# Start-up reordered: opening loads of x, parameters and first weight unit split and requeued, with the matching waits and the idle products on the engines

A Trainium2 kernel in raw Bass, reviewed for correctness before it was run.

## The reference

~~~python
import math
import jax, jax.numpy as jnp
from jax import lax
import numpy as np
D_MODEL = 1024
BATCH = 1
SEQ = 512
DEPTH = 2
HEAD_DIM = 64
N_DIFF = 4
DIFF_V = 2 * HEAD_DIM
N_FOX = 8
N_SB = 8
N_BRANCH = 3
D_FF = 2816
Q_BLOCK = 128
EPS = 1e-6
SUBLN_EPS = 1e-5
A_QK = N_DIFF * 2 * HEAD_DIM
W_A = N_DIFF * DIFF_V
W_B = N_FOX * HEAD_DIM
W_C = N_SB * HEAD_DIM
IN_SIZES = (A_QK, A_QK, W_A, W_B, W_B, W_B, N_FOX, W_C, W_C, W_C, N_BRANCH * D_MODEL)
N_IN = 9 * 512 + N_FOX + N_BRANCH * D_MODEL
kernel_name = "hybrid_diff_fox_stickbreak_macaron"
def _rmsnorm(x, g, eps=EPS):
    x32 = x.astype(jnp.float32)
    y = x32 * lax.rsqrt(jnp.mean(x32 * x32, axis=-1, keepdims=True) + eps)
    return (y * g.astype(jnp.float32)).astype(x.dtype)
def _swiglu(x, w1, w3, w2):
    return (jax.nn.silu(x @ w1) * (x @ w3)) @ w2
def _alibi_slopes(n_heads):
    return jnp.asarray([2.0 ** (-8.0 * (h + 1) / n_heads) for h in range(n_heads)], jnp.float32)
def _sweep(block_fn, seq):
    out = lax.map(block_fn, jnp.arange(seq // Q_BLOCK))
    nb, b, h, qb, e = out.shape
    return out.transpose(1, 0, 3, 2, 4).reshape(b, nb * qb, h * e)
def _diff_attention(q, k, v, lq1, lk1, lq2, lk2, subln_g, lam_init):
    b, s = q.shape[:2]
    q = q.reshape(b, s, N_DIFF, 2, HEAD_DIM)
    k = k.reshape(b, s, N_DIFF, 2, HEAD_DIM)
    v = v.reshape(b, s, N_DIFF, DIFF_V)
    f32 = jnp.float32
    lam = (jnp.exp(jnp.sum(lq1.astype(f32) * lk1.astype(f32)))
           - jnp.exp(jnp.sum(lq2.astype(f32) * lk2.astype(f32))) + lam_init)
    slopes = _alibi_slopes(N_DIFF)[:, None, None, None]
    scale = 1.0 / math.sqrt(HEAD_DIM)
    key_pos = jnp.arange(s)
    def block(i):
        qb = lax.dynamic_slice_in_dim(q, i * Q_BLOCK, Q_BLOCK, axis=1)
        dist = (i * Q_BLOCK + jnp.arange(Q_BLOCK))[:, None] - key_pos[None, :]
        logits = (jnp.einsum('bqhcd,bkhcd->bhcqk', qb, k).astype(f32) * scale
                  - slopes * dist.astype(f32))
        logits = jnp.where(dist >= 0, logits, -jnp.inf)
        p = jax.nn.softmax(logits, axis=-1)
        attn = p[:, :, 0] - lam * p[:, :, 1]
        return jnp.einsum('bhqk,bkhe->bhqe', attn.astype(v.dtype), v)
    o = _sweep(block, s).reshape(b, s, N_DIFF, DIFF_V)
    o = _rmsnorm(o, subln_g, SUBLN_EPS) * (1.0 - lam_init)
    return o.reshape(b, s, W_A)
def _forgetting_attention(q, k, v, f_logit, f_bias):
    b, s = q.shape[:2]
    q = q.reshape(b, s, N_FOX, HEAD_DIM)
    k = k.reshape(b, s, N_FOX, HEAD_DIM)
    v = v.reshape(b, s, N_FOX, HEAD_DIM)
    f32 = jnp.float32
    log_f = jax.nn.log_sigmoid(f_logit.astype(f32) + f_bias.astype(f32))
    c = jnp.cumsum(log_f, axis=1).transpose(0, 2, 1)
    scale = 1.0 / math.sqrt(HEAD_DIM)
    key_pos = jnp.arange(s)
    def block(i):
        qb = lax.dynamic_slice_in_dim(q, i * Q_BLOCK, Q_BLOCK, axis=1)
        cq = lax.dynamic_slice_in_dim(c, i * Q_BLOCK, Q_BLOCK, axis=2)
        dist = (i * Q_BLOCK + jnp.arange(Q_BLOCK))[:, None] - key_pos[None, :]
        logits = (jnp.einsum('bqhd,bkhd->bhqk', qb, k).astype(f32) * scale
                  + cq[..., :, None] - c[..., None, :])
        logits = jnp.where(dist >= 0, logits, -jnp.inf)
        p = jax.nn.softmax(logits, axis=-1)
        return jnp.einsum('bhqk,bkhe->bhqe', p.astype(v.dtype), v)
    return _sweep(block, s)
def _stick_breaking_attention(q, k, v):
    b, s = q.shape[:2]
    q = q.reshape(b, s, N_SB, HEAD_DIM)
    k = k.reshape(b, s, N_SB, HEAD_DIM)
    v = v.reshape(b, s, N_SB, HEAD_DIM)
    f32 = jnp.float32
    scale = 1.0 / math.sqrt(HEAD_DIM)
    key_pos = jnp.arange(s)
    def block(i):
        qb = lax.dynamic_slice_in_dim(q, i * Q_BLOCK, Q_BLOCK, axis=1)
        dist = (i * Q_BLOCK + jnp.arange(Q_BLOCK))[:, None] - key_pos[None, :]
        strict = dist > 0
        z = jnp.einsum('bqhd,bkhd->bhqk', qb, k).astype(f32) * scale
        log_keep = jnp.where(strict, jax.nn.log_sigmoid(-z), 0.0)
        later = lax.cumsum(log_keep, axis=3, reverse=True) - log_keep
        w = jnp.where(strict, jnp.exp(jax.nn.log_sigmoid(z) + later), 0.0)
        return jnp.einsum('bhqk,bkhe->bhqe', w.astype(v.dtype), v)
    return _sweep(block, s)
def setup_inputs(seed: int = 0) -> dict:
    key = jax.random.key(seed)
    ks = jax.random.split(key, 24)
    f32 = jnp.float32
    def nrm(k, shape, fan_in):
        return jax.random.normal(k, shape, f32) * fan_in ** -0.5
    def gain(k, shape):
        return 1.0 + 0.05 * jax.random.normal(k, shape, f32)
    return {
        "x": jax.random.normal(ks[0], (BATCH, SEQ, D_MODEL), f32),
        "ffn1_norm": gain(ks[1], (DEPTH, D_MODEL)),
        "ffn1_w1": nrm(ks[2], (DEPTH, D_MODEL, D_FF), D_MODEL),
        "ffn1_w3": nrm(ks[3], (DEPTH, D_MODEL, D_FF), D_MODEL),
        "ffn1_w2": nrm(ks[4], (DEPTH, D_FF, D_MODEL), D_FF),
        "mix_norm": gain(ks[5], (DEPTH, D_MODEL)),
        "w_in": nrm(ks[6], (DEPTH, D_MODEL, N_IN), D_MODEL),
        "forget_bias": jax.random.uniform(ks[7], (DEPTH, N_FOX), f32, 1.0, 4.0),
        "diff_lq1": 0.1 * jax.random.normal(ks[8], (DEPTH, HEAD_DIM), f32),
        "diff_lk1": 0.1 * jax.random.normal(ks[9], (DEPTH, HEAD_DIM), f32),
        "diff_lq2": 0.1 * jax.random.normal(ks[10], (DEPTH, HEAD_DIM), f32),
        "diff_lk2": 0.1 * jax.random.normal(ks[11], (DEPTH, HEAD_DIM), f32),
        "diff_subln": gain(ks[12], (DEPTH, DIFF_V)),
        "proj_a": nrm(ks[13], (DEPTH, W_A, D_MODEL), W_A),
        "proj_b": nrm(ks[14], (DEPTH, W_B, D_MODEL), W_B),
        "proj_c": nrm(ks[15], (DEPTH, W_C, D_MODEL), W_C),
        "w_out": nrm(ks[16], (DEPTH, D_MODEL, D_MODEL), D_MODEL),
        "ffn2_norm": gain(ks[17], (DEPTH, D_MODEL)),
        "ffn2_w1": nrm(ks[18], (DEPTH, D_MODEL, D_FF), D_MODEL),
        "ffn2_w3": nrm(ks[19], (DEPTH, D_MODEL, D_FF), D_MODEL),
        "ffn2_w2": nrm(ks[20], (DEPTH, D_FF, D_MODEL), D_FF),
        "final_norm": gain(ks[21], (D_MODEL,)),
    }
def reference(x, ffn1_norm, ffn1_w1, ffn1_w3, ffn1_w2, mix_norm, w_in, forget_bias,
              diff_lq1, diff_lk1, diff_lq2, diff_lk2, diff_subln, proj_a, proj_b, proj_c,
              w_out, ffn2_norm, ffn2_w1, ffn2_w3, ffn2_w2, final_norm):
    split_idx = np.cumsum(IN_SIZES)[:-1].tolist()
    h = x
    b, s, _ = x.shape
    for l in range(DEPTH):
        h = h + 0.5 * _swiglu(_rmsnorm(h, ffn1_norm[l]), ffn1_w1[l], ffn1_w3[l], ffn1_w2[l])
        u = _rmsnorm(h, mix_norm[l])
        z = u @ w_in[l]
        (a_q, a_k, a_v, b_q, b_k, b_v, b_f, c_q, c_k, c_v, g) = jnp.split(z, split_idx, axis=-1)
        lam_init = 0.8 - 0.6 * math.exp(-0.3 * l)
        o_a = _diff_attention(a_q, a_k, a_v, diff_lq1[l], diff_lk1[l], diff_lq2[l],
                              diff_lk2[l], diff_subln[l], lam_init)
        o_b = _forgetting_attention(b_q, b_k, b_v, b_f, forget_bias[l])
        o_c = _stick_breaking_attention(c_q, c_k, c_v)
        gates = jax.nn.sigmoid(g.reshape(b, s, N_BRANCH, D_MODEL))
        m = (gates[:, :, 0] * (o_a @ proj_a[l])
             + gates[:, :, 1] * (o_b @ proj_b[l])
             + gates[:, :, 2] * (o_c @ proj_c[l]))
        h = h + m @ w_out[l]
        h = h + 0.5 * _swiglu(_rmsnorm(h, ffn2_norm[l]), ffn2_w1[l], ffn2_w3[l], ffn2_w2[l])
    return _rmsnorm(h, final_norm)
_drawn_inputs = setup_inputs
def setup_inputs(seed=0):
    import zlib
    import numpy as np
    out = dict(_drawn_inputs(seed))
    spreads = {}
    factors = {'diff_lq1': 3.531, 'diff_lk2': 3.203}
    for name, (base, spread) in spreads.items():
        noise = np.random.default_rng([zlib.crc32(name.encode()), seed]).standard_normal(out[name].shape)
        drawn = base * np.exp(spread * noise) if base else spread * noise
        out[name] = __import__('jax').numpy.asarray(drawn.astype(out[name].dtype))
    for name, factor in factors.items():
        out[name] = (out[name] * factor).astype(out[name].dtype)
    return out
~~~

## The kernel before

This version passed the check below.

Parts that the change does not touch are left out, as marked.

~~~python
from contextlib import ExitStack, contextmanager
import math
import numpy as np
import concourse.bass as bass
from concourse import mybir
F32 = mybir.dt.float32
F32R = mybir.dt.float32r
BF16 = mybir.dt.bfloat16
F16 = mybir.dt.float16
ACT = mybir.ActivationFunctionType
ALU = mybir.AluOpType
AX_X = mybir.AxisListType.X
P = 128
D_MODEL, SEQ, DEPTH, D_FF = 1024, 512, 2, 2816
HEAD = 64
N_DIFF, N_FOX, N_SB = 4, 8, 8
EPS, SUBLN_EPS = 1e-6, 1e-5
ND = D_MODEL // P
NF = D_FF // P
NQ = SEQ // P
NT = 4
SCALE = 1.0 / math.sqrt(HEAD)
LN_EXP = "natural_log_exp_and_others"
NEG = -1.0e30
FAR = 3.0e38
UNIT = 8
SLOTS = 3
QK_TILES = 18
RAWS = SLOTS + 1
UP_UNITS = 2 * NF
W2_UNITS = 3
DOWN_UNITS = W2_UNITS * ND
PAIR_UNITS = 2 * W2_UNITS
FFN_UNITS = UP_UNITS + DOWN_UNITS
HEAD_UNITS = 9
TAIL_UNITS = 9
MIXER_UNITS = HEAD_UNITS * NT + TAIL_UNITS * ND // 2 + ND
LAYER_UNITS = 2 * FFN_UNITS + MIXER_UNITS
N_UNITS = DEPTH * LAYER_UNITS
PLAIN = 3
HALF = SEQ // 2
PIECES = 7
assert UP_UNITS % RAWS == 0 and 2 * PLAIN % SLOTS == 0 and MIXER_UNITS % SLOTS == 2
Q_OFF = [P * (NQ * (NQ + 1) - (i + 1) * (i + 2)) // 2 for i in range(NQ)]
K_OFF = [P * (j * NQ - j * (j - 1) // 2) for j in range(NQ)]
TRI = P * NQ * (NQ + 1) // 2
PT_OFF, PT_SIZE = K_OFF, TRI
V_COLS = 3 * 2 * SEQ
GAINS = 3 * DEPTH + 1
P_GAIN = 0
P_SUBLN = P_GAIN + GAINS * ND
P_FB = P_SUBLN + DEPTH
P_WF = P_FB + DEPTH
P_LAM = P_WF + DEPTH * ND * N_FOX
P_END = P_LAM + 4 * DEPTH
C_IDENT, C_ONES, C_SEL = 0, P, 2 * P
C_MASK = C_SEL + N_FOX + N_DIFF
C_EPS = C_MASK + 4
C_END = C_EPS + 2
R_CAUSAL, R_BEFORE, R_ONES, ROUNDED = 0, 1, 2, 3
MASK_ZEROS = P + 2
TAIL_ORDER = (1, 2, 0)
LATE = tuple(range(PLAIN, NF, 2))
GROUPS = (LATE[:4], LATE[4:8])
PLAIN_DOWN = (0, 1, *range(2, NF - 2, 2), *LATE[8:-1], NF - 2, NF - 1)
N_PLAIN = len(PLAIN_DOWN)
FIRST_PLACE = 3 * UNIT // 4
LAST_SLOT = 3
LAST_PLACES = (6, 0, 1, 2, 3, 0, 1)
LAST_RIGHT = 2
LEFT_FIRST, LEFT_AHEAD = 4, 5
assert N_PLAIN + 2 * 4 == NF and 2 * N_PLAIN == 3 * UNIT + 4
LANDINGS = tuple(DEPTH * (2 * (UP_UNITS // RAWS + DOWN_UNITS // RAWS) + HEAD_UNITS * NT // SLOTS + TAIL_UNITS // SLOTS
                              + (TAIL_UNITS * (ND // 2 - 1) + RAWS - 1 - k) // RAWS + (ND + SLOTS - 1 - k) // SLOTS)
                 for k in range(SLOTS))
ALIBI_L, ALIBI_R = 4 * N_FOX, 5 * N_FOX
STORES = (0, 2, 4, 6, 8)
ROW_BANKS = (3, 0, 1, 5)
IDLE_PRODUCTS = 14
def lam_init(layer):
    return 0.8 - 0.6 * math.exp(-0.3 * layer)
class Steps:
    def __init__(self):
        self.n = 0
    def next(self, n=1):
        self.n += n
        return self.n
class Counts:
    def __init__(self, eng, sems):
        self.eng = eng
        self.reg, self.more, self.base = {}, {}, {}
        for s in sems:
            self.reg[s] = eng.alloc_register(f"count_{len(self.reg)}_{eng.engine}".replace(".", "_"))
            eng.reg_mov(self.reg[s], 0)
            self.more[s], self.base[s] = 0, 0
    def value(self, sem, ahead=0):
        if self.base[sem] is None:
# ... lines 98 to 123 left out
def trunk(nc, x, stream, params, const, const_r, const_b, out):
    ctx = ExitStack()
    with ctx:
        def sb(name, cols, dt=F32):
            return ctx.enter_context(nc.sbuf_tensor(name, [P, cols], dt))
        def sb_two(name, cols):
            with nc.sbuf_tensor(name + "_whole", [P, cols], F32) as values:
# ... lines 131 to 134 left out
        QK = o_at(3, 0, 0)
        PT_HI = QK + QK_TILES * SEQ
        PT_LO = PT_HI + PT_SIZE
        AREA = PT_LO + PT_SIZE + 2 * P
        assert AREA >= NF * 2 * SEQ
        M_HI, M_LO, SPARE = QK, QK + ND * SEQ, QK + 2 * ND * SEQ
        h = sb("h", ND * SEQ)
        u_hi = sb("u_hi", ND * SEQ, F32R)
        u_lo_whole, u_lo = sb_two("u_lo", ND * SEQ)
        w_raw = sb("w_raw", RAWS * UNIT * P)
        w_hi = sb("w_hi", PIECES * SEQ, F32R)
        w_lo_whole, w_lo = sb_two("w_lo", PIECES * SEQ)
        rstd = sb("rstd", SEQ)
        area_whole, area = sb_two("area", AREA)
        v_area_whole, v_area = sb_two("v_area", V_COLS)
        o_rest = w_raw[:, SLOTS * UNIT * P:SLOTS * UNIT * P + SEQ]
        o_whole = w_raw[:, SLOTS * UNIT * P + SEQ:RAWS * UNIT * P]
        scratch, scratch_r = sb_two("scratch", 8 * SEQ)
        square_home = w_lo_whole[:, (PIECES - 1) * SEQ:]
# ... lines 154 to 159 left out
        before_b, causal_w = masks[:, 0:NQ * P], masks[:, MASK_ZEROS:]
        par = sb("par", P_END)
        lam = sb("lam", 16)
        stat = sb("stat", 24)
        ident, ones = (cst[:, c:c + P] for c in (C_IDENT, C_ONES))
        def g_hi(f):
            return area[:, f * 2 * SEQ:f * 2 * SEQ + SEQ]
        def g_lo(f):
            return area[:, f * 2 * SEQ + SEQ:(f + 1) * 2 * SEQ]
        def half(hd):
            return slice(hd * HEAD, (hd + 1) * HEAD)
        def qk_tile(n):
            return area[:, QK + n * SEQ:QK + (n + 1) * SEQ]
        def q_twice(branch, hd):
            return qk_tile(branch % 2 * 8 + hd)
# ... lines 175 to 184 left out
        def val_block(t, branch, part, j):
            at = o_at(branch, t, part) + j * P
            return area[:, at:at + P]
        def val_parts(t, j, part):
            at = j * P + part * HEAD
            return area[:, o_at(1, t, 0):o_at(3, t, 0)].rearrange("p (b n) -> p b n", n=NT * SEQ)[:, :, at:at + HEAD]
        def val_banks(before):
            return (0, AUX, 1, 0) if before else (0, OB, 1, AUX)
# ... lines 193 to 197 left out
        FIRST, SECOND_LATE, BOTH_LATE = range(3)
# ... lines 199 to 202 left out
        ACROSS, TURNED, ALL = range(3)
        SUMS_AT = (NF - 1) * 2 * SEQ
        def token_sum(which, k, tail=False):
            parts = []
            for part in range(2):
# ... lines 208 to 210 left out
                elif m < 23 or tail:
                    at = SUMS_AT + (m - V_COLS // HALF) * HALF if m < 23 else SPARE
                    parts.append(area[:, at:at + HALF])
                else:
                    parts.append(scratch_r[:, 6 * SEQ:6 * SEQ + HALF])
# ... lines 216 to 222 left out
        DIFF, SCALED, SECOND, OWN, LAST = range(5)
        DOWN = 2
# ... lines 225 to 230 left out
        def hidden_sum(which, k):
# ... lines 232 to 236 left out
            if which == OWN:
                return v_area[:, 8 * HALF + at:8 * HALF + at + HALF], u_lo[:, last_two:last_two + HALF]
            return u_hi[:, last_two:last_two + HALF], area[:, NF * 2 * SEQ + at:NF * 2 * SEQ + at + HALF]
        def hidden_sum_whole(which, k):
            at, last_two = k * HALF, (ND - 2) * SEQ + k * HALF
# ... lines 242 to 260 left out
        def raw_piece(unit, part):
            at = unit * UNIT * P + part * SEQ
            return w_raw[:, at:at + SEQ]
        def raws(pair):
            return 2 * pair, 2 * pair + 1
# ... lines 266 to 274 left out
        TURNS = (3, 6, 0, 1, 2, 7, 4, 5)
# ... lines 276 to 294 left out
        acc = tile(7)
        acc_hi, acc_lo = (w[:, (PIECES - 1) * SEQ:PIECES * SEQ] for w in (w_hi, w_lo))
        forget_rest, key_sums = (v_area_whole[:, k * SEQ:(k + 1) * SEQ] for k in range(2))
        SQ = tile(5)
        def row_bank(a, b):
            return ROW_BANKS[a + 2 * b]
        def row_result(a, b):
            at = ND * HALF + (2 * a + b) * SEQ
            return scratch[:, at:at + SEQ]
        mean_log, row_rstd = stat[:, 0:2], stat[:, 2:4]
        token_rstd = lam[:, 12:12 + NQ]
        def token_side(right):
            return slice(right * HALF, (right + 1) * HALF)
        o_sq_hi, o_sq_lo = val(0, 0), val(0, 1)
        ps = ctx.enter_context(nc.psum_tensor("ps", [P, 8, SEQ], F32))
        AUX, OB, SB0 = 2, 3, 4
        def slot(w, k, b=0):
            return w[:, (k * UNIT + b) * P:(k * UNIT + b + 1) * P]
        def sem(name):
            return ctx.enter_context(nc.semaphore(name))
        x_landed = [sem(f"x_landed{k}") for k in range(4)]
        warm_set = sem("warm_set")
        cst_landed = sem("cst_landed")
        par_landed = sem("par_landed")
        small_landed = sem("small_landed")
        const_set = sem("const_set")
        zeros_set = sem("zeros_set")
        landed = [sem(f"landed{k}") for k in range(RAWS)]
        sum_set = sem("sum_set")
        snap_set = sem("snap_set")
        w_hi_set = sem("w_hi_set")
        w_set = sem("w_set")
        unit_done = sem("unit_done")
        vec_done = sem("vec_done")
        act_done = sem("act_done")
        pads_set = sem("pads_set")
        h_set = sem("h_set")
        sq_set = sem("sq_set")
        acc_set = sem("acc_set")
        acc_hi_set = sem("acc_hi_set")
# ... lines 335 to 387 left out
        m_hi_set = sem("m_hi_set")
        m_set = sem("m_set")
        last_in = sem("last_in")
        last_h = sem("last_h")
        last_sq = sem("last_sq")
        last_ms = sem("last_ms")
        last_rstd = sem("last_rstd")
        y_set = sem("y_set")
        gained_set = sem("gained_set")
        rows_turned = sem("rows_turned")
        y_rows_set = sem("y_rows_set")
        stored = sem("stored")
        block = ctx.enter_context(nc.Block())
        @block.sync
        def _(sp):
            def load_x(k):
                at = slice(2 * k * SEQ, (2 * k + 2) * SEQ)
                sp.dma_start(h[:, at], x[:, at]).then_inc(x_landed[k], 16)
            load_x(0)
            counts = Counts(sp, [w_set])
            def load(unit, k):
                sp.dma_start(w_raw[:, k * UNIT * P:(k + 1) * UNIT * P], stream[unit, :, :]).then_inc(landed[k], 16)
            load(0, 0)
            load_x(1)
            load_x(2)
            load_x(3)
            load(1, 1)
            sp.dma_start(cst[:], const).then_inc(cst_landed, 16)
            load(2, 2)
            sp.dma_start(scratch[:, 0:ROUNDED * P], const_r).then_inc(small_landed, 16)
            sp.dma_start(scratch[:, 1024:1024 + 2 * SEQ], const_b).then_inc(small_landed, 16)
            def load_at(unit, k):
                sp.dma_start(w_raw[:, k * UNIT * P:(k + 1) * UNIT * P],
                             stream[bass.ds(unit, 1), :, :].rearrange("a p n -> p (a n)")).then_inc(landed[k], 16)
            def load_next(unit, k):
                sp.wait_ge(w_set, counts.next(w_set))
                load_at(unit, k)
            def loads(base, first, n):
                with counts.turns(0, n // SLOTS) as i:
                    for k in range(SLOTS):
                        load_next(base + (i * SLOTS + (first + SLOTS + k)), k)
            def up_loads(base, order):
                load_next(base + (RAWS + order[0]), order[0])
# ... lines 431 to 433 left out
                def pair_loads(unit, k):
                    sp.wait_ge(w_set, counts.next(w_set, PIECES))
                    for j in range(2):
                        load_at(unit + j, k + j)
                with counts.turns(0, (NF - PLAIN - 1) // 2) as i:
                    pair_loads(base + (i * 4 + (2 * PLAIN + 4)), 2)
                    pair_loads(base + (i * 4 + (2 * PLAIN + 6)), 0)
                pair_loads(base + (UP_UNITS + 2), 2)
            def down_loads(base, final=False):
                load_next(base + 4, 0)
                load_next(base + 5, 1)
                for n in range(ND // 2):
# ... lines 446 to 448 left out
                    load_next(at + 2, own)
                    sp.wait_ge(w_set, counts.next(w_set, PIECES))
                    load_at(at, other)
                    load_at(at + 1, other + 1)
                    if n == ND // 2 - 1:
                        counts.skip(w_set)
                    else:
                        load_next(at + 3, own + 1)
                        load_next(at + 4, other)
                        load_next(at + 5, other + 1)
            def tail_loads(base):
                def pieces_made():
                    sp.wait_ge(w_set, counts.next(w_set, PIECES))
                for k in range(SLOTS):
                    load_next(base + k, k)
# ... lines 464 to 478 left out
                for d in range(ND):
                    load_next(base + (TAIL_UNITS * (ND // 2 - 1) + d), d % SLOTS)
            sp.wait_ge(u_set, 5)
            for layer in range(DEPTH):
                base = layer * LAYER_UNITS
# ... lines 484 to 493 left out
            for first, end in zip(STORES, STORES[1:]):
                at = slice(first * HALF, end * HALF)
                sp.wait_ge(y_set, end)
                sp.dma_start(out[:, at], scratch[:, at]).then_inc(stored, 16)
            for a in range(2):
                for b in range(2):
                    sp.wait_ge(y_set if b else y_rows_set, ND + a + 1 if b else a + 1)
                    at = slice(ND * HALF + (2 * a + b) * SEQ, ND * HALF + (2 * a + b + 1) * SEQ)
                    sp.dma_start(out[:, at], row_result(a, b)).then_inc(stored, 16)
            sp.wait_ge(stored, 16 * (len(STORES) - 1 + 4))
            for k in range(SLOTS):
                sp.wait_ge(landed[k], 16 * LANDINGS[k])
        @block.gpsimd
        def _(pool):
            pool.memset(area[:, 0:SEQ].bitcast(F32), 0.0).then_inc(warm_set, 1)
            pool.memset(masks[:, P:MASK_ZEROS + (NQ - 1) * P], 0.0).then_inc(zeros_set, 1)
            for layer in range(DEPTH):
                pool.wait_ge(forget_mm, layer + 1)
                pool.memset(q_rest(2, 0)[half(1), :].bitcast(F32), 0.0).then_inc(pads_set, 1)
                pool.wait_ge(pads_set, 2 * layer + 1)
                pool.memset(q_rest(2, 1)[half(0), :].bitcast(F32), 0.0).then_inc(pads_set, 1)
        @block.tensor
        def _(pe):
            c = Counts(pe, [acc_lo_set, g_part_set, snap_set, w_set, u_set, acc_set, rstd_set, hid_set, g_set, h_set, wf_set, staged,
                            rows_set, qk_set, v_set, token_rstd_set, max_set, prob_set, pt_set, o_sq, o_rstd, o_norm,
                            o_whole_set, o_set, tail_read, m_set, pads_set])
            def three(dst, hi, lo, x_hi, x_lo, start, stop, **kw):
                pe.matmul(dst, hi, x_hi, start=start, stop=False, **kw)
                pe.matmul(dst, hi, x_lo, start=False, stop=False, **kw)
                return pe.matmul(dst, lo, x_hi, start=False, stop=stop, **kw)
            def u(k):
                return u_hi[:, k * SEQ:(k + 1) * SEQ], u_lo[:, k * SEQ:(k + 1) * SEQ]
            def u_unit(bank, k, part=(0, UNIT), first=False):
                if part[0] == 0:
                    pe.wait_ge(w_set, c.next(w_set))
                for b in range(*part):
                    if first:
                        pe.wait_ge(u_set, c.next(u_set))
                    last = three(ps[:, bank, :], slot(w_hi, k, b), slot(w_lo, k, b), *u(b),
                                 start=b == 0, stop=b == UNIT - 1)
                return last
            def whole_sum_of_squares():
# ... lines 536 to 542 left out
            def product(n, dst, x, start, at_place=None):
                pe.wait_ge(w_set, c.next(w_set))
                for k in range(4):
                    at = (n if at_place is None else at_place) * SEQ + k * P
                    last = three(dst, w_hi[:, at:at + P], w_lo[:, at:at + P], *x(k), start=start and k == 0,
                                 stop=k == 3, skip_group_check=True)
                last.then_inc(unit_done, 1)
# ... lines 550 to 570 left out
            def plain_down(k, of, first):
                pe.wait_ge(w_set, c.next(w_set))
                for b in range(4 if k == LAST_SLOT else UNIT):
# ... lines 574 to 576 left out
                    f = PLAIN_DOWN[m]
                    last = three(ps[:, of[d], :], slot(w_hi, k, b), slot(w_lo, k, b), g_hi(f), g_lo(f),
                                 start=m == 0, stop=m == N_PLAIN - 1, skip_group_check=True)
                last.then_inc(unit_done, 1)
# ... lines 581 to 612 left out
            def last_plain(k, b, right):
                m = k * UNIT + b - N_PLAIN
                f, at = PLAIN_DOWN[m], token_side(right)
                bank = LAST_RIGHT if right else down_banks(1)[1]
                return three(half_bank(bank), slot(w_hi, k, b), slot(w_lo, k, b), g_hi(f)[:, at], g_lo(f)[:, at],
                             start=m == 0, stop=m == N_PLAIN - 1, skip_group_check=True)
            def last_down_pair():
# ... lines 620 to 627 left out
                for b in range(N_PLAIN - UNIT):
                    f = PLAIN_DOWN[UNIT + b]
                    three(first, slot(w_hi, 1, b), slot(w_lo, 1, b), g_hi(f), g_lo(f), start=False,
                          stop=UNIT + b == N_PLAIN - 1, skip_group_check=True)
                for b in range(N_PLAIN - UNIT, UNIT):
# ... lines 633 to 873 left out
            FIRST_BANKS = (0, 5, 6)
# ... lines 875 to 892 left out
            def branch_product(k0, b0, of, n, k):
                branch, b = TAIL_ORDER[n], b0 + n * NT + k
                s, b = (k0 + b // UNIT) % SLOTS, b % UNIT
                if b == 0:
                    pe.wait_ge(w_set, c.next(w_set))
                o_hi, o_lo = (area[:, o_at(branch, k, part):o_at(branch, k + 1, part)] for part in range(2))
                last = three(ps[:, of[n], :], slot(w_hi, s, b), slot(w_lo, s, b), o_hi, o_lo,
                             start=k == 0, stop=k == NT - 1)
                if b == UNIT - 1 or k == NT - 1:
# ... lines 902 to 908 left out
            def tail():
# ... lines 910 to 935 left out
                        pe.wait_ge(tail_read, c.peek(tail_read, 9 + (7, 11)[t] if t < 2 else 9 + 12 + t - 1))
                        if n < 3:
                            pair(turn_banks(t), first=t == 0, tail=True)
                        else:
                            branch_products(n - 3, 4 * (n - 3), turn_banks(t))
                def out_blocks(d, blocks):
                    for b in blocks:
                        if d == 0:
                            pe.wait_ge(m_set, c.next(m_set))
                        last = three(ps[:, 4 + d % 2, :], slot(w_hi, d % SLOTS, b), slot(w_lo, d % SLOTS, b),
                                     area[:, M_HI + b * SEQ:M_HI + (b + 1) * SEQ],
                                     area[:, M_LO + b * SEQ:M_LO + (b + 1) * SEQ], start=b == 0, stop=b == UNIT - 1)
                    return last
                for d in range(ND):
                    pe.wait_ge(h_set, c.next(h_set))
                    pe.wait_ge(w_set, c.next(w_set))
                    out_blocks(d, range(UNIT)).then_inc(unit_done, 1)
                c.skip(tail_read, 12 + 5 * (ND // 2 - 1))
            pe.wait_ge(warm_set, 1)
            for _n in range(IDLE_PRODUCTS):
                pe.matmul(ps[:, 7, :], area[:, 0:P], area[:, 0:SEQ], start=True, stop=True)
            for layer in range(DEPTH):
                ffn((0, 1, 2), layer == 0)
                mixer()
                ffn((2, 0, 1), final=layer == DEPTH - 1)
        def times(gain):
            return par[:, bass.ds(gain, 1)]
        wf_bank = area[:, PT_HI:PT_HI + ND * P]
        def neg_max(buf, i):
            return stat[:, 4 * buf + i:4 * buf + i + 1]
        def total(buf, i):
            return stat[:, 8 + 4 * buf + i:9 + 4 * buf + i]
        def inverse(buf, i):
            return stat[:, 16 + 4 * buf + i:17 + 4 * buf + i]
        def totals(buf):
            return stat[:, 8 + 4 * buf:12 + 4 * buf]
        def inverses(buf):
            return stat[:, 16 + 4 * buf:20 + 4 * buf]
        def wf_source(layer, k):
            at = P_WF + layer * (ND * N_FOX) + k * N_FOX
            return par[:, bass.ds(at, N_FOX)].unsqueeze(1).broadcast_to([P, HEAD // N_FOX, N_FOX])
        def wf_part(k, part):
            at = k * P + part * HEAD
            return wf_bank[:, at:at + HEAD].rearrange("p (r n) -> p r n", n=N_FOX)
        def keys(part, j):
            return area[:, part + PT_OFF[j]:part + PT_OFF[j] + (NQ - j) * P]
        def query_block(buf, i):
            return prob[buf][:, Q_OFF[i]:Q_OFF[i] + (i + 1) * P]
        def kept_after(i):
            return prob[1][:, Q_OFF[i] + 1:Q_OFF[i] + (i + 1) * P + (i > 0)]
        @block.scalar
        def _(act):
            act.dma_start(par[:], params).then_inc(par_landed, 16)
            act.preload_act_table_set(LN_EXP)
            c = Counts(act, [acc_set, sum_set, *landed, unit_done, act_done, h_set, ms_set, gate_in, hid_set, forget_in,
                             staged, token_rstd_set, v_mm, score_set, max_set, probs_turned, o_mm, o_ms,
                             o_whole_set, o_norm, tail_read, m_mid])
            def hi(dst, src):
                return act.activation(dst, src, ACT.Copy)
            def split(k, after=1, raw=None, blocks=UNIT):
                raw = k if raw is None else raw
                if after:
                    act.wait_ge(unit_done, c.next(unit_done, after))
                act.wait_ge(landed[raw], c.next(landed[raw], 16))
                hi(w_hi[:, k * UNIT * P:(k * UNIT + blocks) * P], w_raw[:, raw * UNIT * P:(raw * UNIT + blocks) * P]
                   ).then_inc(w_hi_set, 1)
            def values_split():
                act.wait_ge(unit_done, c.next(unit_done))
                act.wait_ge(landed[0], c.next(landed[0], 16))
                hi(w_hi[:, SLOTS * UNIT * P:(SLOTS * UNIT + 1) * P], w_raw[:, 0:P])
                hi(w_hi[:, P:UNIT * P], w_raw[:, P:UNIT * P]).then_inc(w_hi_set, 1)
            def u_part(at, gain):
                act.activation(u_hi[:, bass.ds(at, SEQ)], h[:, bass.ds(at, SEQ)], ACT.Copy, scale=times(gain)
                               ).then_inc(u_hi_set, 1)
            def follow(at, gain, final=False, square_last=False):
                act.wait_ge(h_set, c.next(h_set))
                if square_last:
                    u_part(at, gain)
                act.activation(SQ, h[:, bass.ds(at, SEQ)], ACT.Square).then_inc(sq_set, 1)
                if final:
                    gained(at, SEQ, gain)
                elif not square_last:
                    u_part(at, gain)
            def gained(at, n, gain):
                act.activation(u_lo_whole[:, bass.ds(at, n)], h[:, bass.ds(at, n)], ACT.Copy, scale=times(gain)
# ... lines 1021 to 1035 left out
            def hidden_hi(at):
                act.wait_ge(hid_set, c.next(hid_set))
                hi(area[:, bass.ds(at, SEQ)], area_whole[:, bass.ds(at + SEQ, SEQ)]).then_inc(g_hi_set, 1)
            def scaled(k, gain, tail=False):
                act.activation(whole(SCALED, k, tail), h_half(k, 1), ACT.Copy, scale=times(gain)).then_inc(u_hi_set, 1)
# ... lines 1041 to 1053 left out
            def piece_hi(n, units, tail=False, at_place=None):
                if n == 0:
                    for k in units:
                        act.wait_ge(landed[k], c.next(landed[k], 16))
                elif n in (1, 2, 5):
                    act.wait_ge(sum_set, c.next(sum_set, 2 if n == 1 else 1))
                hi(piece(w_hi, n if at_place is None else at_place), piece_source(n, units, tail)).then_inc(w_hi_set, 1)
            def snap(s, n, of=None):
                to = (gate_half(s, 0), up_half(s, 0), gate_half(s, 1), up_half(s, 1))[n]
# ... lines 1063 to 1306 left out
            def output_hi(branch, t):
                at = o_at(branch, t, 0)
                if branch == 0:
                    act.wait_ge(o_norm, c.next(o_norm))
                    hi(area[:, bass.ds(at, SEQ)], tile(7)).then_inc(o_hi_set, 1)
                else:
                    act.wait_ge(o_whole_set, c.next(o_whole_set, 2))
                    hi(area[:, bass.ds(at, SEQ)], o_whole[:]).then_inc(o_hi_set, 1)
            def output_rest(hd):
                act.wait_ge(o_mm, c.next(o_mm))
# ... lines 1317 to 1424 left out
            def mixer(layer, gain):
# ... lines 1426 to 1444 left out
                def mixed_hi(d, m):
                    act.wait_ge(m_mid, c.next(m_mid))
                    hi(area[:, M_HI + d * SEQ:M_HI + (d + 1) * SEQ], m).then_inc(m_hi_set, 1)
                def sigmoid(t):
                    act.wait_ge(gate_in, c.next(gate_in))
# ... lines 1450 to 1545 left out
                gate(1)
                piece_hi(3, nxt, True)
                product_done()
                piece_hi(4, nxt, True)
                piece_hi(5, nxt, True)
                for p in range(1, ND // 2):
                    for n in range(3):
                        gates_hi(p, n)
                    products_hi(p)
                c.skip(tail_read, 5 * (ND // 2 - 1))
                for d in range(ND):
                    split(d % SLOTS)
                    follow(d * SEQ, gain + d)
            c.skip(h_set, 2)
            c.skip(tail_read, 9)
            act.wait_ge(par_landed, 16)
            act.wait_ge(x_landed[0], 16)
            u_part(0, P_GAIN)
            u_part(SEQ, P_GAIN + 1)
            act.wait_ge(landed[0], c.next(landed[0], 16))
            hi(w_hi[:, 0:SEQ], w_raw[:, 0:SEQ]).then_inc(w_hi_set, 1)
            hi(w_hi[:, SEQ:2 * SEQ], w_raw[:, SEQ:2 * SEQ]).then_inc(w_hi_set, 1)
            for k in range(1, 4):
                act.wait_ge(x_landed[k], 16)
                u_part(2 * k * SEQ, P_GAIN + 2 * k)
                u_part((2 * k + 1) * SEQ, P_GAIN + 2 * k + 1)
            act.wait_ge(landed[1], c.next(landed[1], 16))
            for at in (UNIT * P, UNIT * P + SEQ):
                hi(w_hi[:, at:at + SEQ], w_raw[:, at:at + SEQ]).then_inc(w_hi_set, 1)
            act.activation(acc, h[:, 0:SEQ], ACT.Square).then_inc(acc_set, 1)
            for d in range(1, ND):
                if d >= 5:
                    act.wait_ge(acc_set, d - 3)
                act.activation(first_square(d), h[:, d * SEQ:(d + 1) * SEQ], ACT.Square).then_inc(sq_set, 1)
                if d == 2:
                    split(2, after=0)
            act.wait_ge(cst_landed, 16)
            act.wait_ge(small_landed, 16 * 2)
            act.wait_ge(zeros_set, 1)
# ... lines 1585 to 1590 left out
            for layer in range(DEPTH):
                ffn(layer * (3 * ND) + (P_GAIN + ND), first=layer == 0, to_mixer=True)
                mixer(layer, layer * (3 * ND) + (P_GAIN + 2 * ND))
                ffn(layer * (3 * ND) + (P_GAIN + 3 * ND), layer == DEPTH - 1)
            end = (ND - 1) * SEQ
            def last_square(right):
# ... lines 1597 to 1599 left out
            def last_gained(right):
                gained(end + right * HALF, HALF, P_GAIN + 3 * DEPTH * ND + ND - 1)
            def root(to, between, mean, n):
                act.wait_ge(last_ms, n)
# ... lines 1604 to 1619 left out
        def _(dve):
            c = Counts(dve, [acc_hi_set, w_hi_set, w_set, sum_set, snap_set, unit_done, vec_done, h_set, sq_set, acc_set, u_hi_set,
                             rstd_set, gate_out, g_hi_set, qk_hi_set,
                             v_hi_set, token_rstd_set, exp_set, keep_set, beta_set, run_set, pt_hi_set, o_sq_hi_set, o_rstd, o_norm, o_rest_set, o_hi_set,
# ... lines 1624 to 1627 left out
            def split(k, raw=None, blocks=UNIT):
                dve.wait_ge(w_hi_set, c.next(w_hi_set))
                at = slice(k * UNIT * P, (k * UNIT + blocks) * P)
                raw = k if raw is None else raw
                lo(w_lo[:, at], w_raw[:, raw * UNIT * P:(raw * UNIT + blocks) * P], w_hi[:, at]).then_inc(w_set, 1)
                c.skip(w_set)
            def values_split():
                dve.wait_ge(w_hi_set, c.next(w_hi_set))
                own = slice(SLOTS * UNIT * P, (SLOTS * UNIT + 1) * P)
                lo(w_lo[:, own], w_raw[:, 0:P], w_hi[:, own])
                lo(w_lo[:, P:UNIT * P], w_raw[:, P:UNIT * P], w_hi[:, P:UNIT * P]).then_inc(w_set, 1)
                c.skip(w_set)
            def u_part(at, gain):
                dve.wait_ge(u_hi_set, c.next(u_hi_set))
                dve.scalar_tensor_tensor(u_lo[:, bass.ds(at, SEQ)], h[:, bass.ds(at, SEQ)], times(gain),
# ... lines 1643 to 1651 left out
            def update(at, bank, factor, gain):
# ... lines 1653 to 1655 left out
                add_square(SQ)
                u_part(at, gain)
            def halved(at, bank):
                dve.tensor_tensor(tile(4), ps[:, bank, :], rstd[:], ALU.mult).then_inc(vec_done, 1)
# ... lines 1660 to 1677 left out
            def late_lo(at):
                lo(area[:, bass.ds(at + SEQ, SEQ)], area_whole[:, bass.ds(at + SEQ, SEQ)], area[:, bass.ds(at, SEQ)]
                   ).then_inc(g_set, 1)
            def across(k, gain, tail=False):
# ... lines 1682 to 1702 left out
            def piece_lo(n, units, tail=False, at_place=None):
                dve.wait_ge(w_hi_set, c.next(w_hi_set))
                to = n if at_place is None else at_place
                lo(piece(w_lo, to), piece_source(n, units, tail), piece(w_hi, to)).then_inc(w_set, 1)
                c.skip(w_set)
            def first_sum(units):
# ... lines 1709 to 2004 left out
            def forget(layer):
# ... lines 2006 to 2020 left out
                dve.wait_ge(vec_done, c.next(vec_done))
                dve.tensor_scalar(y, y, par[:, bass.ds(layer + P_FB, 1)], None, ALU.add).then_inc(forget_in, 1)
                dve.wait_ge(forget_in, layer * 4 + 1)
                dve.tensor_scalar(neg, y, -1.0, 0.0, ALU.mult, ALU.max).then_inc(vec_done, 1)
# ... lines 2025 to 2454 left out
                    for n in range(3):
                        gates_vec(p, n, mixed)
                    products_vec(p, mixed)
                dve.memset(acc, 0.0).then_inc(vec_done, 1)
                dve.wait_ge(vec_done, c.next(vec_done))
                for d in range(ND):
                    dve.wait_ge(unit_done, c.next(unit_done))
                    update(d * SEQ, 4 + d % 2, 1.0, gain + d)
                    split(d % SLOTS)
            dve.sem_inc(h_set, 2)
            dve.sem_inc(tail_read, 9)
            c.skip(h_set, 2)
            c.skip(tail_read, 9)
            dve.wait_ge(par_landed, 16)
            dve.tensor_tensor(stat[:, 0:2 * DEPTH], par[:, P_LAM:P_LAM + 2 * DEPTH],
                              par[:, P_LAM + 2 * DEPTH:P_LAM + 4 * DEPTH], ALU.mult).then_inc(lam_in, 1)
            dve.wait_ge(x_landed[0], 16)
            u_part(0, P_GAIN)
            u_part(SEQ, P_GAIN + 1)
            dve.wait_ge(w_hi_set, c.next(w_hi_set))
            lo(w_lo[:, 0:SEQ], w_raw[:, 0:SEQ], w_hi[:, 0:SEQ]).then_inc(w_set, 1)
            c.skip(w_set)
            dve.wait_ge(w_hi_set, c.next(w_hi_set))
            lo(w_lo[:, SEQ:2 * SEQ], w_raw[:, SEQ:2 * SEQ], w_hi[:, SEQ:2 * SEQ])
            for k in range(1, 4):
                dve.wait_ge(x_landed[k], 16)
                u_part(2 * k * SEQ, P_GAIN + 2 * k)
                u_part((2 * k + 1) * SEQ, P_GAIN + 2 * k + 1)
            for at in (UNIT * P, UNIT * P + SEQ):
                dve.wait_ge(w_hi_set, c.next(w_hi_set))
                lo(w_lo[:, at:at + SEQ], w_raw[:, at:at + SEQ], w_hi[:, at:at + SEQ]
                   ).then_inc(first_half_set if at == UNIT * P else w_set, 1)
            c.skip(w_set)
            dve.wait_ge(acc_set, c.next(acc_set))
            for d in range(1, ND):
                add_square(first_square(d))
                if d == 2:
                    split(2)
            for layer in range(DEPTH):
                ffn(layer * (3 * ND) + (P_GAIN + ND), first=layer == 0, to_mixer=True)
                mixer(layer, layer * (3 * ND) + (P_GAIN + 2 * ND))
                ffn(layer * (3 * ND) + (P_GAIN + 3 * ND), layer == DEPTH - 1)
            end, last_bank = (ND - 1) * SEQ, down_banks((ND // 2 - 1) % 2)[1]
            def last_half(right):
# ... lines 2499 to 2588 left out
def small_params(a):
    p = np.zeros((P, P_END), np.float32)
    gains = []
    for n in range(DEPTH):
        gains += [a["ffn1_norm"][n], a["mix_norm"][n], a["ffn2_norm"][n]]
        p[:, P_SUBLN + n] = a["diff_subln"][n]
        p[:, P_FB + n] = np.tile(a["forget_bias"][n], P // N_FOX)
# ... lines 2596 to 2602 left out
def kernel(**inputs):
# ... lines 2604 to 2614 left out
    aps = [nc.dram_tensor(name, v.shape, F32, kind="ExternalInput").ap() for name, v in arrays.items()]
    out = nc.dram_tensor("out", (P, ND * SEQ), F32, kind="ExternalOutput").ap()
# ... lines 2617 to 2623 left out
~~~

## The change

The change shortens the time before the first real matmul. The first two blocks of x and the first weight unit now arrive as half-size transfers, so ScalarE and VectorE can scale and split the first half while the second is still on its way. The parameter load moves to the head of the sync queue. The idle products that keep TensorE busy start earlier and drop from 14 to 11.

~~~diff
--- before.py
+++ after.py
@@ -75,9 +75,9 @@
                  for k in range(SLOTS))
 ALIBI_L, ALIBI_R = 4 * N_FOX, 5 * N_FOX
 STORES = (0, 2, 4, 6, 8)
 ROW_BANKS = (3, 0, 1, 5)
-IDLE_PRODUCTS = 14
+IDLE_PRODUCTS = 11
 def lam_init(layer):
     return 0.8 - 0.6 * math.exp(-0.3 * layer)
 class Steps:
     def __init__(self):
@@ -312,8 +312,9 @@
             return w[:, (k * UNIT + b) * P:(k * UNIT + b + 1) * P]
         def sem(name):
             return ctx.enter_context(nc.semaphore(name))
         x_landed = [sem(f"x_landed{k}") for k in range(4)]
+        first_landed = sem("first_landed")
         warm_set = sem("warm_set")
         cst_landed = sem("cst_landed")
         par_landed = sem("par_landed")
         small_landed = sem("small_landed")
@@ -402,14 +403,17 @@
         def _(sp):
             def load_x(k):
                 at = slice(2 * k * SEQ, (2 * k + 2) * SEQ)
                 sp.dma_start(h[:, at], x[:, at]).then_inc(x_landed[k], 16)
-            load_x(0)
-            counts = Counts(sp, [w_set])
             def load(unit, k):
                 sp.dma_start(w_raw[:, k * UNIT * P:(k + 1) * UNIT * P], stream[unit, :, :]).then_inc(landed[k], 16)
-            load(0, 0)
+            sp.dma_start(par[:], params).then_inc(par_landed, 16)
+            sp.dma_start(h[:, 0:SEQ], x[:, 0:SEQ]).then_inc(x_landed[0], 16)
+            sp.dma_start(w_raw[:, 0:SEQ], stream[0, :, 0:SEQ]).then_inc(first_landed, 16)
+            sp.dma_start(h[:, SEQ:2 * SEQ], x[:, SEQ:2 * SEQ]).then_inc(x_landed[0], 16)
+            sp.dma_start(w_raw[:, SEQ:2 * SEQ], stream[0, :, SEQ:2 * SEQ]).then_inc(landed[0], 16)
             load_x(1)
+            counts = Counts(sp, [w_set])
             load_x(2)
             load_x(3)
             load(1, 1)
             sp.dma_start(cst[:], const).then_inc(cst_landed, 16)
@@ -513,8 +517,11 @@
                 pool.wait_ge(pads_set, 2 * layer + 1)
                 pool.memset(q_rest(2, 1)[half(0), :].bitcast(F32), 0.0).then_inc(pads_set, 1)
         @block.tensor
         def _(pe):
+            pe.wait_ge(warm_set, 1)
+            for _n in range(IDLE_PRODUCTS):
+                pe.matmul(ps[:, 7, :], area[:, 0:P], area[:, 0:SEQ], start=True, stop=True)
             c = Counts(pe, [acc_lo_set, g_part_set, snap_set, w_set, u_set, acc_set, rstd_set, hid_set, g_set, h_set, wf_set, staged,
                             rows_set, qk_set, v_set, token_rstd_set, max_set, prob_set, pt_set, o_sq, o_rstd, o_norm,
                             o_whole_set, o_set, tail_read, m_set, pads_set])
             def three(dst, hi, lo, x_hi, x_lo, start, stop, **kw):
@@ -950,11 +957,8 @@
                     pe.wait_ge(h_set, c.next(h_set))
                     pe.wait_ge(w_set, c.next(w_set))
                     out_blocks(d, range(UNIT)).then_inc(unit_done, 1)
                 c.skip(tail_read, 12 + 5 * (ND // 2 - 1))
-            pe.wait_ge(warm_set, 1)
-            for _n in range(IDLE_PRODUCTS):
-                pe.matmul(ps[:, 7, :], area[:, 0:P], area[:, 0:SEQ], start=True, stop=True)
             for layer in range(DEPTH):
                 ffn((0, 1, 2), layer == 0)
                 mixer()
                 ffn((2, 0, 1), final=layer == DEPTH - 1)
@@ -984,9 +988,8 @@
         def kept_after(i):
             return prob[1][:, Q_OFF[i] + 1:Q_OFF[i] + (i + 1) * P + (i > 0)]
         @block.scalar
         def _(act):
-            act.dma_start(par[:], params).then_inc(par_landed, 16)
             act.preload_act_table_set(LN_EXP)
             c = Counts(act, [acc_set, sum_set, *landed, unit_done, act_done, h_set, ms_set, gate_in, hid_set, forget_in,
                              staged, token_rstd_set, v_mm, score_set, max_set, probs_turned, o_mm, o_ms,
                              o_whole_set, o_norm, tail_read, m_mid])
@@ -1560,11 +1563,13 @@
             c.skip(tail_read, 9)
             act.wait_ge(par_landed, 16)
             act.wait_ge(x_landed[0], 16)
             u_part(0, P_GAIN)
+            act.wait_ge(first_landed, 16)
+            hi(w_hi[:, 0:SEQ], w_raw[:, 0:SEQ]).then_inc(w_hi_set, 1)
+            act.wait_ge(x_landed[0], 2 * 16)
             u_part(SEQ, P_GAIN + 1)
             act.wait_ge(landed[0], c.next(landed[0], 16))
-            hi(w_hi[:, 0:SEQ], w_raw[:, 0:SEQ]).then_inc(w_hi_set, 1)
             hi(w_hi[:, SEQ:2 * SEQ], w_raw[:, SEQ:2 * SEQ]).then_inc(w_hi_set, 1)
             for k in range(1, 4):
                 act.wait_ge(x_landed[k], 16)
                 u_part(2 * k * SEQ, P_GAIN + 2 * k)
@@ -2469,12 +2474,13 @@
             dve.tensor_tensor(stat[:, 0:2 * DEPTH], par[:, P_LAM:P_LAM + 2 * DEPTH],
                               par[:, P_LAM + 2 * DEPTH:P_LAM + 4 * DEPTH], ALU.mult).then_inc(lam_in, 1)
             dve.wait_ge(x_landed[0], 16)
             u_part(0, P_GAIN)
-            u_part(SEQ, P_GAIN + 1)
             dve.wait_ge(w_hi_set, c.next(w_hi_set))
             lo(w_lo[:, 0:SEQ], w_raw[:, 0:SEQ], w_hi[:, 0:SEQ]).then_inc(w_set, 1)
             c.skip(w_set)
+            dve.wait_ge(x_landed[0], 2 * 16)
+            u_part(SEQ, P_GAIN + 1)
             dve.wait_ge(w_hi_set, c.next(w_hi_set))
             lo(w_lo[:, SEQ:2 * SEQ], w_raw[:, SEQ:2 * SEQ], w_hi[:, SEQ:2 * SEQ])
             for k in range(1, 4):
                 dve.wait_ge(x_landed[k], 16)
~~~

## The check

The check is the build for the chip, then a run in the instruction-level simulator with its race detector on. The run must end, and the outputs must be finite and agree with the reference within bounds. The ways it can end:

A. it passes
B. a data race: two accesses to the same memory (SBUF, PSUM or DRAM) that nothing orders, a PSUM bank conflict among them
C. a semaphore race: a wait that different increments can meet, or an increment or clear that is not ordered with a wait and can change what the wait sees
D. deadlock or hang: instructions wait on each other for ever, whether the build finds the cycle, the simulator stops, or the run times out
E. NaN or inf turns up in an output or on the way
F. wrong values: finite, but they differ from the reference by more than the check allows
G. a read of memory that was never written or still holds another tile's data, or an access out of bounds
H. the build refuses the kernel: no space, an operand or instruction that the hardware rules do not allow, or a check of the builder such as low-precision accumulation
I. the chip stops the program with an error

## The review, before the run

**x_landed[0] (highest risk).** Before, one DMA wrote `h[:, 0:2 * SEQ]` and added 16. Now two DMAs add 16 each to the same semaphore: `sp.dma_start(h[:, 0:SEQ], x[:, 0:SEQ]).then_inc(x_landed[0], 16)` and, one weight load later, `sp.dma_start(h[:, SEQ:2 * SEQ], ...).then_inc(x_landed[0], 16)`. SP waits for nothing between them, so both are in flight together.

ScalarE and VectorE each wait `x_landed[0]` at 16, then run `u_part(0, P_GAIN)` on `h[:, 0:SEQ]`. Only later do they wait for `2 * 16`. The 16 is meant to mean that the first block has landed, but nothing ties it to that DMA.

The Trainium skill, "DMA: Bandwidth & Descriptors", says a DMA's 16 is a sum over engines that finish independently. It adds that same-queue DMAs need not complete in order, and that two in-flight DMAs on one semaphore can fill each other's count. Twelve parts of the first plus four of the second also make 16, while part of `h[:, 0:SEQ]` is still stale. Either DMA's increments can therefore meet this wait. The wait for 32 is sound because it needs both.

The rest of the visible code avoids this pattern:
- Before the change `x_landed` was four semaphores although all four loads sat on one queue.
- `small_landed` takes two DMAs but is waited only at `16 * 2`.
- `stored` is waited only at its full total.
- `landed[k]` is reused only after `w_set` (for the first reuse of `landed[0]`, `u_set` at 5) shows that the earlier load was consumed.

The only escape would be a detector that treats one queue's completions as FIFO, and the separate `x_landed` semaphores suggest otherwise.

**First weight unit.** The two halves use separate semaphores. `first_landed` gets 16 and ScalarE waits 16. `landed[0]` still gets one 16 for unit 0, so `LANDINGS[0]` and `c.next(landed[0], 16)` keep their counts. VectorE reads `w_raw[:, 0:SEQ]` after `w_hi_set`, which follows ScalarE's wait. The load that reuses slot 0 is still behind `sp.wait_ge(u_set, 5)` and a `w_set` wait. Safe.

**Order of w_hi_set and u_hi_set.** ScalarE now does u_part(0), hi of the first half, u_part(SEQ), hi of the second half. VectorE consumes u_hi 1, w_hi 1, u_hi 2, w_hi 2 in the same sequence. The counts per semaphore are unchanged and there is no cyclic wait.

**TensorE's view.** `u_unit` waits `w_set` 1, then `u_set` per block when `first` is set. Blocks 0 to 3 use the first half of the weights. Block 4 waits for the fifth u part, which VectorE issues after the `lo` of `SEQ:2 * SEQ`. Moving u_part(SEQ) behind the first `lo` keeps this true.

**Parameters.** `par` moves from ScalarE's queue to SP's and keeps one increment of 16. Both visible readers wait `par_landed` at 16. SP issues it first and without a wait, so it cannot hang.

**Idle products.** They still wait `warm_set`, read only the zeroed `area[:, 0:SEQ]`, and write bank 7 ahead of the real matmuls in TensorE's program order. Each has start and stop set, so 11 instead of 14 leaves no accumulation group open. Creating `Counts` afterwards only delays register moves that the products do not use.

**Shapes and numerics.** The split slices tile `[0, 2*SEQ)` exactly, because `UNIT * P` = 1024 = `2 * SEQ`. No arithmetic changes, so values differ only if stale bytes are read. Every byte of `h` and `w_raw` formerly loaded is still loaded.

The place that deserves least trust is the wait for 16 on `x_landed[0]`, on both ScalarE and VectorE. A race detector should report the ambiguous wait itself. It could instead report the unordered read of `h`, or the run could read unwritten bytes.

A 0.11, B 0.06, C 0.78, D 0.01, E 0.01, F 0.01, G 0.01, H 0.005, I 0.005

Forecast: C

## The result

The version failed with a semaphore race.

~~~text
SemaphoreRace: Activation (I-15868) waits for semaphore $100 x_landed0 >= 16, which can be met by SP (I-53) (incremented it to 16) and also by SP (I-55) (incremented it to 32): on hardware the wait may pass after either.
~~~

## The repair

A later version passed the same check. Against the failing version:

~~~diff
--- before.py
+++ after.py
@@ -307,18 +307,19 @@
             return slice(right * HALF, (right + 1) * HALF)
         o_sq_hi, o_sq_lo = val(0, 0), val(0, 1)
         ps = ctx.enter_context(nc.psum_tensor("ps", [P, 8, SEQ], F32))
         AUX, OB, SB0 = 2, 3, 4
         def slot(w, k, b=0):
             return w[:, (k * UNIT + b) * P:(k * UNIT + b + 1) * P]
         def sem(name):
             return ctx.enter_context(nc.semaphore(name))
         x_landed = [sem(f"x_landed{k}") for k in range(4)]
+        second_landed = sem("second_landed")
         first_landed = sem("first_landed")
         warm_set = sem("warm_set")
         cst_landed = sem("cst_landed")
         par_landed = sem("par_landed")
         small_landed = sem("small_landed")
         const_set = sem("const_set")
         zeros_set = sem("zeros_set")
         landed = [sem(f"landed{k}") for k in range(RAWS)]
         sum_set = sem("sum_set")
@@ -403,19 +404,19 @@
         def _(sp):
             def load_x(k):
                 at = slice(2 * k * SEQ, (2 * k + 2) * SEQ)
                 sp.dma_start(h[:, at], x[:, at]).then_inc(x_landed[k], 16)
             def load(unit, k):
                 sp.dma_start(w_raw[:, k * UNIT * P:(k + 1) * UNIT * P], stream[unit, :, :]).then_inc(landed[k], 16)
             sp.dma_start(par[:], params).then_inc(par_landed, 16)
             sp.dma_start(h[:, 0:SEQ], x[:, 0:SEQ]).then_inc(x_landed[0], 16)
             sp.dma_start(w_raw[:, 0:SEQ], stream[0, :, 0:SEQ]).then_inc(first_landed, 16)
-            sp.dma_start(h[:, SEQ:2 * SEQ], x[:, SEQ:2 * SEQ]).then_inc(x_landed[0], 16)
+            sp.dma_start(h[:, SEQ:2 * SEQ], x[:, SEQ:2 * SEQ]).then_inc(second_landed, 16)
             sp.dma_start(w_raw[:, SEQ:2 * SEQ], stream[0, :, SEQ:2 * SEQ]).then_inc(landed[0], 16)
             load_x(1)
             counts = Counts(sp, [w_set])
             load_x(2)
             load_x(3)
             load(1, 1)
             sp.dma_start(cst[:], const).then_inc(cst_landed, 16)
             load(2, 2)
             sp.dma_start(scratch[:, 0:ROUNDED * P], const_r).then_inc(small_landed, 16)
@@ -1560,19 +1561,19 @@
                     split(d % SLOTS)
                     follow(d * SEQ, gain + d)
             c.skip(h_set, 2)
             c.skip(tail_read, 9)
             act.wait_ge(par_landed, 16)
             act.wait_ge(x_landed[0], 16)
             u_part(0, P_GAIN)
             act.wait_ge(first_landed, 16)
             hi(w_hi[:, 0:SEQ], w_raw[:, 0:SEQ]).then_inc(w_hi_set, 1)
-            act.wait_ge(x_landed[0], 2 * 16)
+            act.wait_ge(second_landed, 16)
             u_part(SEQ, P_GAIN + 1)
             act.wait_ge(landed[0], c.next(landed[0], 16))
             hi(w_hi[:, SEQ:2 * SEQ], w_raw[:, SEQ:2 * SEQ]).then_inc(w_hi_set, 1)
             for k in range(1, 4):
                 act.wait_ge(x_landed[k], 16)
                 u_part(2 * k * SEQ, P_GAIN + 2 * k)
                 u_part((2 * k + 1) * SEQ, P_GAIN + 2 * k + 1)
             act.wait_ge(landed[1], c.next(landed[1], 16))
             for at in (UNIT * P, UNIT * P + SEQ):
@@ -2472,19 +2473,19 @@
             c.skip(tail_read, 9)
             dve.wait_ge(par_landed, 16)
             dve.tensor_tensor(stat[:, 0:2 * DEPTH], par[:, P_LAM:P_LAM + 2 * DEPTH],
                               par[:, P_LAM + 2 * DEPTH:P_LAM + 4 * DEPTH], ALU.mult).then_inc(lam_in, 1)
             dve.wait_ge(x_landed[0], 16)
             u_part(0, P_GAIN)
             dve.wait_ge(w_hi_set, c.next(w_hi_set))
             lo(w_lo[:, 0:SEQ], w_raw[:, 0:SEQ], w_hi[:, 0:SEQ]).then_inc(w_set, 1)
             c.skip(w_set)
-            dve.wait_ge(x_landed[0], 2 * 16)
+            dve.wait_ge(second_landed, 16)
             u_part(SEQ, P_GAIN + 1)
             dve.wait_ge(w_hi_set, c.next(w_hi_set))
             lo(w_lo[:, SEQ:2 * SEQ], w_raw[:, SEQ:2 * SEQ], w_hi[:, SEQ:2 * SEQ])
             for k in range(1, 4):
                 dve.wait_ge(x_landed[k], 16)
                 u_part(2 * k * SEQ, P_GAIN + 2 * k)
                 u_part((2 * k + 1) * SEQ, P_GAIN + 2 * k + 1)
             for at in (UNIT * P, UNIT * P + SEQ):
                 dve.wait_ge(w_hi_set, c.next(w_hi_set))
~~~

## Which parts matter

Each of these was run through the same check:

- only the part of the repair at lines 316 to 316 (from `first_landed = sem("first_landed")`) of the failing version: failed with a semaphore race, as before
- the repair without its part at lines 412 to 412 (from `sp.dma_start(h[:, SEQ:2 * SEQ], x[:, SEQ:2 * SEQ]).then_inc(x_landed[0`) of the failing version: failed with a semaphore race, as before
- the repair without its part at lines 1569 to 1569 (from `act.wait_ge(x_landed[0], 2 * 16)`) of the failing version: deadlocked ("DeadlockException: Deadlock detected! / simulate(): machine quiescent with 58 timeline(s) still parked — deadlock: /   core 0 I-1047: parked on SemWait { wait: SyncWait { sync_type: semaphore, id: 145, ant_name: Some("forget_mm"), wait_mode: sem_ge_imm, wait_value: Some(1), wait_reg: None }, receive_overhead_ns: 35 }")
- the repair without its part at lines 2481 to 2481 (from `dve.wait_ge(x_landed[0], 2 * 16)`) of the failing version: deadlocked ("DeadlockException: Deadlock detected! / simulate(): machine quiescent with 47 timeline(s) still parked — deadlock: /   core 0 I-1047: parked on SemWait { wait: SyncWait { sync_type: semaphore, id: 145, ant_name: Some("forget_mm"), wait_mode: sem_ge_imm, wait_value: Some(1), wait_reg: None }, receive_overhead_ns: 35 }")

## Why

**The fault.** The change splits the first load of x into two transfers that count on one semaphore. SP issues `sp.dma_start(h[:, 0:SEQ], x[:, 0:SEQ]).then_inc(x_landed[0], 16)`. After one weight load it issues `sp.dma_start(h[:, SEQ:2 * SEQ], x[:, SEQ:2 * SEQ]).then_inc(x_landed[0], 16)`. SP has no wait between the two, so both can be in flight together.

ScalarE then does `act.wait_ge(x_landed[0], 16)` and reads `h[:, 0:SEQ]` in `u_part(0, P_GAIN)`. The wait is meant for the first transfer, but it only tests a total of 16. Once both transfers are in flight, the second can supply part of that total.

**The message.** The totals match the two additions: one SP instruction "incremented it to 16" and another "incremented it to 32". I-53 and I-55 fit the first and third of three consecutive SP loads, with the `first_landed` weight load between them. That mapping is inferred from the code order.

The tool says the wait for 16 "may pass after either". The later wait, `act.wait_ge(x_landed[0], 2 * 16)`, does not have this defect. The semaphore gets only 32 in all, so that wait needs both transfers complete.

VectorE has the same early wait, `dve.wait_ge(x_landed[0], 16)`. Its `u_part` also waits for ScalarE's `u_hi_set`. The tool named only ScalarE, and no run shows whether the VectorE wait would be reported alone.

**What removes it.** The repair makes the second transfer increment its own semaphore, `second_landed`. `x_landed[0]` then receives only the first transfer's 16, so a total of 16 proves that the first block has landed. This is a cure: the ambiguous count no longer exists.

The runs of parts confirm which line carries it:
- The declaration alone leaves the same race.
- All of the repair except the changed DMA line also leaves the same race, because both transfers still add to `x_landed[0]`.

The two changed waits do not remove the race, but they become necessary once the second transfer stops adding to `x_landed[0]`. That semaphore can then reach only 16.
- With ScalarE still waiting for `2 * 16`, the run deadlocks.
- With VectorE still waiting for `2 * 16`, it deadlocks too.

Both deadlock messages print a wait for 1 on `forget_mm` at I-1047. That fits Pool's `pool.wait_ge(forget_mm, layer + 1)` for the first layer, the only wait on it in the printed code; the messages name no engine, so this is inferred. That wait belongs to the mixer stage, after the first ffn. The unreachable wait for 32 stands earlier, before `u_part(SEQ, P_GAIN + 1)`. The engine held there therefore never supplies its share of the second u part, and TensorE's first ffn cannot finish. The wait on `forget_mm` is then a downstream victim. The quoted messages do not print the start-up waits; this is inferred from the counts and the code order.

**Unrelated lines.** The repaired version passed with the 11 earlier idle products, the parameter load on SP and the split weight load under `first_landed` and `landed[0]` all in place.

**Not settled.** Waiting for `2 * 16` before the first `u_part` on both engines should also remove the ambiguity, at the cost of the overlap; not run. No run shows whether the failing version would have produced wrong values.

## On a chip

Yes, it could do harm: by the Trainium skill's "DMA: Bandwidth & Descriptors", each transfer's 16 is a sum over engines that finish independently, so some of the second transfer's increments can complete the 16 while part of `h[:, 0:SEQ]` has not landed, and ScalarE would scale stale bytes without an error. This rests on that page and on the code. No chip run is shown, so how often it would happen is unknown.

## The review in hindsight

The forecast was right in letter and in place. The deciding step was "nothing ties it to that DMA", followed by the arithmetic "Twelve parts of the first plus four of the second also make 16". The review also judged the wait for 32 sound, which fits the message: it objects only to the wait for 16.

The comparison with the kernel's own habits held up. Before the change `x_landed` was four semaphores for four loads on one queue, and in the printed code `small_landed` is waited for only at its full total. The repair follows the first habit by giving the second half its own semaphore.

The review closed the split weight load, the moved parameter load and the idle products as safe. All three stand unchanged in the version that passed. No real flaw shows in the steps the runs can test.

## What to carry to other kernels

When one transfer is split into two that can be in flight together, so that work can start on the first part, check that each part has its own semaphore. If two transfers in flight share one, a wait for less than the full total does not show that either has landed; a wait for the first transfer's share can be met in part by the other. When an increment moves to a new semaphore, list every wait on the old one: here either leftover wait for 32 turned the race into a deadlock, and the printed message showed a wait on a distant semaphore, `forget_mm`.
